# A change to a kernel

A Trainium2 kernel in raw Bass. Each change is traced through the code before it is run; then its result is given, and at the end why.

## The inputs

From the reference program:

~~~python
D_MODEL = 2048
BATCH = 1
SEQ = 256
DEPTH = 2
D_MIX = D_MODEL
ATTN_HEAD_DIM = 64
ATTN_Q_HEADS = (D_MIX // 2) // ATTN_HEAD_DIM
ATTN_KV_HEADS = ATTN_Q_HEADS // 8
ATTN_Q_WIDTH = ATTN_Q_HEADS * ATTN_HEAD_DIM
ATTN_KV_WIDTH = ATTN_KV_HEADS * ATTN_HEAD_DIM
WINDOW = 128
ATTN_BLOCK = WINDOW
ROPE_THETA = 10000.0
HGRN_HEAD_DIM = 128
HGRN_HEADS = (D_MIX // 4) // HGRN_HEAD_DIM
HGRN_WIDTH = HGRN_HEADS * HGRN_HEAD_DIM
MLSTM_HEAD_DIM = 128
MLSTM_HEADS = (D_MIX // 4) // MLSTM_HEAD_DIM
MLSTM_WIDTH = MLSTM_HEADS * MLSTM_HEAD_DIM
MLSTM_CONV = 4
CHUNK = 64
IN_SIZES = (ATTN_Q_WIDTH, ATTN_KV_WIDTH, ATTN_KV_WIDTH,
            HGRN_WIDTH, HGRN_WIDTH, HGRN_WIDTH, HGRN_WIDTH,
            2 * MLSTM_WIDTH, MLSTM_WIDTH, MLSTM_WIDTH, MLSTM_HEADS, MLSTM_HEADS)
IN_DIM = sum(IN_SIZES)
MIX_OUT = ATTN_Q_WIDTH + HGRN_WIDTH + MLSTM_WIDTH
PEER_HEADS = 8
PEER_NKEYS = 128
PEER_EXPERTS = PEER_NKEYS * PEER_NKEYS
PEER_TOPK = 16
PEER_KEY_DIM = 256
TINY = 1e-30
def setup_inputs(seed: int = 0) -> dict:
    key = jax.random.key(seed)
    ks = jax.random.split(key, 17)
    def nrm(k, shape, scale):
        return jax.random.normal(k, shape, jnp.float32) * scale
    return {
        'x': nrm(ks[0], (BATCH, SEQ, D_MODEL), 1.0),
        'norm_mix': 1.0 + nrm(ks[1], (DEPTH, D_MODEL), 0.02),
        'w_in': nrm(ks[2], (DEPTH, D_MODEL, IN_DIM), D_MODEL ** -0.5),
        'w_out': nrm(ks[3], (DEPTH, MIX_OUT, D_MODEL), MIX_OUT ** -0.5),
        'attn_sinks': nrm(ks[4], (DEPTH, ATTN_Q_HEADS), 0.5),
        'hgrn_lb_logits': nrm(ks[5], (DEPTH, HGRN_WIDTH), 0.5),
        'hgrn_out_norm': 1.0 + nrm(ks[6], (DEPTH, HGRN_WIDTH), 0.02),
        'mlstm_conv': nrm(ks[7], (DEPTH, MLSTM_CONV, 2 * MLSTM_WIDTH), MLSTM_CONV ** -0.5),
        'mlstm_i_bias': nrm(ks[8], (DEPTH, MLSTM_HEADS), 0.1),
        'mlstm_f_bias': jnp.linspace(3.0, 6.0, MLSTM_HEADS, dtype=jnp.float32)[None, :]
                        + nrm(ks[9], (DEPTH, MLSTM_HEADS), 0.1),
        'norm_ffn': 1.0 + nrm(ks[10], (DEPTH, D_MODEL), 0.02),
        'peer_query': nrm(ks[11], (DEPTH, D_MODEL, PEER_HEADS * PEER_KEY_DIM), D_MODEL ** -0.5),
        'peer_sub_keys': nrm(ks[12], (DEPTH, 2, PEER_HEADS, PEER_NKEYS, PEER_KEY_DIM // 2),
                             (PEER_KEY_DIM // 2) ** -0.5),
        'peer_u': nrm(ks[13], (DEPTH, PEER_EXPERTS, D_MODEL), D_MODEL ** -0.5),
        'peer_v': nrm(ks[14], (DEPTH, PEER_EXPERTS, D_MODEL), PEER_TOPK ** -0.5),
        'norm_final': 1.0 + nrm(ks[15], (D_MODEL,), 0.02),
    }
def setup_inputs(seed=0):
    import zlib
    import numpy as np
    out = dict(_drawn_inputs(seed))
    spreads = {}
    factors = {'attn_sinks': 4.618,
     'hgrn_out_norm': 3.004,
     'mlstm_i_bias': 22.761,
     'norm_final': 7.534,
     'norm_ffn': 2.808}
    for name, (base, spread) in spreads.items():
        noise = np.random.default_rng([zlib.crc32(name.encode()), seed]).standard_normal(out[name].shape)
        drawn = base * np.exp(spread * noise) if base else spread * noise
        out[name] = jnp.asarray(drawn.astype(out[name].dtype))
    for name, factor in factors.items():
        out[name] = (out[name] * factor).astype(out[name].dtype)
    return out
~~~

## The kernel

This version passes the check below. Parts that the changes do not touch are left out, as marked.

~~~python
from contextlib import ExitStack
import numpy as np
import concourse.bass as bass
from concourse import mybir
ALU = mybir.AluOpType
ACT = mybir.ActivationFunctionType
F32 = mybir.dt.float32
F32R = mybir.dt.float32r
U32 = mybir.dt.uint32
I32 = mybir.dt.int32
AX_X = mybir.AxisListType.X
P = 128
SEQ, D, DEPTH = 256, 2048, 2
NB = SEQ // P
NC = D // P
EPS, NEG, TINY = 1e-6, -1e30, 1e-30
DH, NQ, NKV = 64, 16, 2
NH = 4
CONV = 4
HEADS, NKEYS, TOPK = 8, 128, 16
EXPERTS = NKEYS * NKEYS
FLOOR = 2.0 ** -60
COLS = dict(qa=0, ka=1024, va=1152, qh=1280, fh=1792, ih=2304, gh=2816, qkm=3328, vm=4352, om=4864, gates=5376)
SLABS = [("fh", COLS["fh"], 512), ("qh", COLS["qh"], 512), ("kv", COLS["ka"], 256 + 2 * NH), ("qa0", 0, 512),
# ... lines 25 to 30 stand in the diff
IN_PIECES, PIECES = 4 * NS, 4 * (NS + NO)
RAWS, HIS, LOS = 2, 3, 2
# ... lines 33 to 40 left out
GROUPS = HEADS * NB
RING = 4
# ... lines 43 to 47 left out
CONST = {}
# ... lines 49 to 66 left out
    half = DH // 2
# ... lines 68 to 71 left out
    a, _ = CONST["pick"]
# ... lines 73 to 77 left out
    def __init__(self, sem, per_layer, start=0):
        self.sem, self.per_layer, self.start = sem, per_layer, start
    def upto(self, layer, n):
        return layer * self.per_layer + (n + self.start)
def trunk(nc, x, norm_mix, w_in, w_out, attn_sinks, hgrn_lb_logits, hgrn_out_norm, mlstm_conv, mlstm_i_bias,
          mlstm_f_bias, norm_ffn, peer_query, peer_sub_keys, peer_u, peer_v, norm_final, consts, out):
    with ExitStack() as ctx:
        def sb(name, shape, dt=F32):
            return ctx.enter_context(nc.sbuf_tensor(name, shape, dt))
        def signal(name, per_layer, start=0):
            return Signal(ctx.enter_context(nc.semaphore(name)), per_layer, start)
        cst = sb("cst", [P, NCONST])
        xs = sb("xs", [P, NB, D])
        hn = sb("hn", [P, NB, D])
# ... lines 92 to 94 left out
        lo = [sb(f"lo{i}", [P, QC * 512]) for i in range(LOS)]
        keysT = sb("keysT", [P, 2 * HEADS, NKEYS])
        gain = sb("gain", [P, D])
        work = sb("work", [P, 4 * NC * 256])
        PS = ctx.enter_context(nc.psum_tensor("PS", [P, 8, 512], F32))
        ones = sb("ones", [P, P])
        diag = sb("diag", [P, RING, P])
# ... lines 102 to 107 left out
        qp_odd = sb("qp_odd", [P, 2 * SEQ])
# ... lines 109 to 111 left out
        ss = sb("ss", [P, NB])
        ssq = sb("ssq", [P, NB, NO])
        rms = sb("rms", [P, NB])
        rstd = sb("rstd", [P, NB])
# ... lines 116 to 120 left out
        gnat = sb("gnat", [P, NB, 2 * NH])
# ... lines 122 to 135 left out
        ident = const("ident")
# ... lines 137 to 139 left out
        silq = region(0, 1024).rearrange("p (h t) -> p h t", h=NH)
        kk = region(1024, 1024).rearrange("p (h t) -> p h t", h=NH)
        cum = region(2048, 1024).rearrange("p (h t) -> p h t", h=NH)
# ... lines 143 to 146 left out
        kvraw = region(8704, 512).rearrange("p (b n) -> p b n", b=NB)
        qraw = region(9216, 2048).rearrange("p (b n) -> p b n", b=NB)
        cin = region(11264, 2048).rearrange("p (m t) -> p m t", m=2 * NH)
        cout = region(13312, 2048).rearrange("p (m t) -> p m t", m=2 * NH)
        vh = keysT[:, 8:16, :].rearrange("p a n -> p (a n)").rearrange("p (b n) -> p b n", b=NB)
# ... lines 152 to 160 left out
        gsilu = region(10240, 1024).rearrange("p (b n) -> p b n", b=NB)
        vaug = region(15360, 1024).rearrange("p (b h n) -> p b h n", b=NB, h=NH)
# ... lines 163 to 165 left out
        om_sig = region(5120, 1024).rearrange("p (b n) -> p b n", b=NB)
# ... lines 167 to 169 left out
        keys = region(0, D).rearrange("p (a n) -> p a n", a=2 * HEADS)
        ffn_gain = region(D, D)
# ... lines 172 to 177 stand in the diff
        topif = tk[:, 64:96].rearrange("p (s k) -> p s k", s=2)
# ... lines 179 to 193 left out
        def pair(j):
            return PS[:, 2 * (j % 2):2 * (j % 2) + 2, :]
# ... lines 196 to 206 left out
        def bank(i, n=1):
            return PS[:, i:i + n, :].rearrange("p b n -> p (b n)")
        const_loaded = signal("const_loaded", 0)
        consts_loaded = signal("consts_loaded", 0)
        x_loaded = [signal(f"x_loaded{b}", 0) for b in range(NB)]
        gain_loaded = signal("gain_loaded", 2 * 16)
        gain_used = signal("gain_used", 1, start=1)
        small_loaded = signal("small_loaded", 4 * 16)
        hgain_loaded = signal("hgain_loaded", 16)
# ... lines 216 to 220 left out
        pieces_used = signal("pieces_used", PIECES, start=1)
# ... lines 222 to 224 left out
        wq_lo_ready = signal("wq_lo_ready", QPIECES, start=1)
# ... lines 226 to 234 stand in the diff
        turned_dve = signal("turned_dve", 3 * 8)
        turned_act = signal("turned_act", 3 * 8)
        setup_turned = signal("setup_turned", 0)
        logits_ready = signal("logits_ready", 0)
# ... lines 239 to 245 stand in the diff
        level_exp = signal("level_exp", NL + 1)
# ... lines 247 to 296 left out
        vidx_ready = signal("vidx_ready", GROUPS, start=1)
# ... lines 298 to 306 left out
        sum_taken = signal("sum_taken", GROUPS, start=1)
        stored = signal("stored", 0)
        waits = {e: signal(f"waits_{e}", 0) for e in ("sp", "pe", "dve", "pool")}
        block = ctx.enter_context(nc.Block())
        def stop_until(engine, name, sem, value):
            engine.wait_ge(sem, value)
            engine.sem_inc(waits[name].sem, 1)
        def layer_of(t, l):
            return t[l:l + 1]
        @block.sync
# ... lines 317 to 324 stand in the diff
                    mat, c0, n = (w_in, SLABS[j][1], SLABS[j][2]) if j < NS else (w_out, (j - NS) * 512, 512)
                    if p >= RAWS:
                        stop_until(sp, "sp", lo_ready.sem, lo_ready.upto(l, p - RAWS + 1))
                    dst = landing(p)[:, 0:QC * n].rearrange("p (c n) -> p c n", c=QC)
                    src = layer_of(mat, l)[:, q * QC * P:(q + 1) * QC * P, :].rearrange("a (c p) n -> p (a c) n", p=P)
                    m = n if j != KV else 2 * P
                    sp.dma_start(dst[:, :, 0:m], src[:, :, c0:c0 + m]).then_inc(second_loaded.sem if p == 1 else raw_loaded[p % RAWS].sem, 16)
# ... lines 332 to 342 stand in the diff
                sp.dma_start(sinks[:], layer_of(attn_sinks, l).partition_broadcast(P)).then_inc(small_loaded.sem, 16)
                sp.dma_start(gate_bias[:, :, 0:NH], layer_of(mlstm_i_bias, l).partition_broadcast(P)).then_inc(small_loaded.sem, 16)
# ... lines 345 to 352 stand in the diff
                stop_until(sp, "sp", mixed.sem, mixed.upto(l, 2))
# ... lines 354 to 367 left out
                stop_until(sp, "sp", lo_ready.sem, lo_ready.upto(l, PIECES - 1))
                load_query(QP)
                for j in range(QP + 1, QPIECES):
                    stop_until(sp, "sp", wq_lo_ready.sem, wq_lo_ready.upto(l, j))
                    load_query(j)
            stop_until(sp, "sp", vidx_ready.sem, vidx_ready.upto(DEPTH, 0))
# ... lines 374 to 379 left out
        def _(pe):
# ... lines 381 to 389 left out
            def turn_mix(l, f):
                g, b = mix_tile(f)
                if l > 0 and f == 0:
                    pe.wait_ge(top_taken.sem, top_taken.upto(l, 0))
                if b == 1:
                    pe.wait_ge(turned_dve.sem, turned_dve.upto(l, f - 3))
                pe.wait_ge(normed.sem, normed.upto(l, g // 2 + 1 if b == 0 else 3 + g))
                transposed(f, hn, g, b)
# ... lines 398 to 401 left out
            def project(l, p):
                j, q = p // 4, p % 4
                name, _, n = SLABS[j] if j < NS else ("w_out", 0, 512)
# ... lines 405 to 407 left out
                dst = pair(j)
                for i in range(QC):
                    c = QC * q + i
                    first, last = c == 0, c == NC - 1
# ... lines 412 to 416 left out
                    else:
                        for b in range(NB):
# ... lines 419 to 424 stand in the diff
                    stop_until(pe, "pe", small_loaded.sem, small_loaded.upto(l, 4 * 16))
                    pe.transpose(PS[:, 7, 0:CONV * 2 * NH], conv_rows[:], ident[0:CONV * 2 * NH, 0:CONV * 2 * NH]).then_inc(conv_turned.sem, 1)
# ... lines 427 to 506 left out
                def spread_m():
                    pe.wait_ge(attn_taken.sem, attn_taken.upto(l, NBATCH))
                    a, _ = CONST["pick"]
# ... lines 510 to 517 left out
                def m_scores(i):
# ... lines 519 to 521 left out
                    for j in range(2):
                        h = 2 * i + j
                        pe.matmul(PS[:, base + j, 0:SEQ], cout[:, NH + h, 0:P], cout[:, h, :], start=True, stop=True)
                        mm = pe.matmul(PS[:, base + j, SEQ:SEQ + P], cout[:, NH + h, P:SEQ], cout[:, h, P:SEQ], start=True, stop=True)
# ... lines 526 to 532 stand in the diff
                                w = mp[:, h, b * P:(b + 1) * P] if kb == 0 else mp[:, h, SEQ:SEQ + P]
                                pe.matmul(PS[:, 4 + b, h * P:(h + 1) * P], w, vaug[:, kb, h, :], start=(kb == 0), stop=(kb == b))
# ... lines 535 to 582 left out
                steps[IN_PIECES] = lambda: turn_mixed(2)
                steps[IN_PIECES + 1] = lambda: turn_mixed(3)
# ... lines 585 to 598 stand in the diff
                    for i in range(4):
                        c = 4 * g + i
                        t = pe.transpose(PS[:, slab_bank(g, b), i * P:(i + 1) * P], hn[:, b, c * P:(c + 1) * P], ident)
                    t.then_inc(turned.sem, 1)
                def turn_slab(g):
# ... lines 604 to 606 left out
                    for b in range(NB):
                        if g > 0:
                            pe.wait_ge(turned_dve.sem, turned_dve.upto(l, 16 + NB * (g - 1) + b + 1))
                        turn_block(g, b)
                def turn_last(b):
# ... lines 612 to 622 stand in the diff
                        pe.wait_ge(turned_dve.sem, turned_dve.upto(l, 8 + NB * (p % 4 + 1)))
                    project(l, p)
                    steps.get(p, nothing)()
                    if p == IN_PIECES + 5:
                        pe.wait_ge(keys_loaded.sem, keys_loaded.upto(l, 2 * HEADS * 16))
# ... lines 628 to 737 left out
                for k in range(TOPK):
# ... lines 739 to 746 stand in the diff
                act.wait_ge(turned.sem, n + 1)
                act.activation(hT[0][:, 4 * g:4 * g + 4, b * P:(b + 1) * P].bitcast(F32R),
                               bank(4 + f % 4).rearrange("p (c t) -> p c t", c=4), ACT.Copy).then_inc(turned_act.sem, 1)
            def take_mix(l, fs):
                for f in fs:
                    take_tile(turned.upto(l, f), f, *mix_tile(f))
            def round_piece(l, p):
                act.wait_ge(*landed(l, p))
                if p >= HIS:
                    act.wait_ge(pieces_used.sem, pieces_used.upto(l, p - HIS + 1))
                elif p == 0:
                    act.wait_ge(query_done.sem, query_done.upto(l, 0))
                act.activation(hi[p % HIS][:, 0:width(p)].bitcast(F32R), landing(p)[:, 0:width(p)], ACT.Copy
                               ).then_inc(hi_ready.sem, 1)
# ... lines 761 to 775 stand in the diff
                    done[0] = max(done[0], n)
                def drain(j):
                    round_to(4 * j + 6)
# ... lines 779 to 807 stand in the diff
                    act.wait_ge(level_diff.sem, level_diff.upto(l, i + 1))
# ... lines 809 to 815 left out
                def batch_exps(n):
# ... lines 817 to 821 left out
                    for i in range(nh):
                        h = h0 + i
                        a = act.activation(pr[:, i, :], pr[:, i, :], ACT.Exp, bias=nmx[:, b, h:h + 1], scale=DH ** -0.5,
                                           accum_out=rowsum[:, b, h:h + 1])
                    a.then_inc(exped.sem, 1)
# ... lines 827 to 832 stand in the diff
                act.activation(cum, cum, ACT.Ln)
                act.activation(wts[0], wts[0], ACT.Ln, scale=1.0 / FLOOR).then_inc(ln_ready.sem, 1)
# ... lines 835 to 849 left out
                round_to(26)
# ... lines 851 to 860 stand in the diff
                batch_exps(5)
                act.wait_ge(conved.sem, conved.upto(l, 4))
                act.activation(cout, cout, ACT.Silu).then_inc(silued.sem, 1)
# ... lines 864 to 965 left out
                def diagonals(h, b, ks, last=False):
                    g = h * NB + b
                    if ks[0] == 0:
                        act.wait_ge(act_ready.sem, l * GROUPS + g + 1)
                    for k in ks:
                        n = k // 2 if last else k
                        act.wait_ge(v_free.sem, v_free.upto(l, g * TOPK + n - RING + 1))
                        act.activation(diag[:, n % RING, :], ident, ACT.Copy, scale=act_k[:, b, k:k + 1]).then_inc(diag_ready.sem, 1)
# ... lines 974 to 1004 left out
                if l + 1 < DEPTH:
                    round_piece(l + 1, 0)
# ... lines 1007 to 1030 stand in the diff
            for l in range(DEPTH):
                def row(table, idx, dst, free, count, loaded):
# ... lines 1033 to 1079 left out
        def _(dve):
            def bc(ap, shape):
                return ap.to_broadcast(shape)
# ... lines 1083 to 1112 left out
            def variance(b, stage):
                dve.wait_ge(sumsq_ready.sem, stage)
                if b is not None and b == 1:
                    dve.tensor_reduce(ss[:, 1:2], ssq[:, 1:2, :], AX_X, ALU.add)
                    dve.drain()
                cols = slice(0, NB) if b is None else slice(b, b + 1)
                dve.tensor_scalar(ss[:, cols], ss[:, cols], 1.0 / D, EPS, ALU.mult, ALU.add).then_inc(var_ready.sem, 1)
            def invert(b, stage):
                cols = slice(0, NB) if b is None else slice(b, b + 1)
# ... lines 1122 to 1127 stand in the diff
                for a in range(0, D, n):
                    dve.scalar_tensor_tensor(out=hn[:, b, a:a + n], in0=xs[:, b, a:a + n], scalar=rstd[:, b:b + 1], in1=gain[:, a:a + n],
                                             op0=ALU.mult, op1=ALU.mult).then_inc(normed.sem, 1)
                if b == 1:
                    dve.drain().then_inc(gain_used.sem, 1)
# ... lines 1133 to 1136 left out
            def take_mix(l, fs):
                for f in fs:
                    take_tile(turned_act.upto(l, f), f, *mix_tile(f))
            def split_piece(l, p):
                dve.wait_ge(hi_ready.sem, hi_ready.upto(l, p + 1))
                if p >= LOS:
# ... lines 1143 to 1161 stand in the diff
                    done[0] = max(done[0], n)
                split_to(3)
                if l == 0:
                    dve.wait_ge(consts_loaded.sem, 16)
# ... lines 1166 to 1169 left out
                dve.wait_ge(conv_turned.sem, conv_turned.upto(l, 1))
# ... lines 1171 to 1176 stand in the diff
                    dve.tensor_scalar(cum[:, h, :], cum[:, h, :], lb[:, 1, h:h + 1], lb[:, 0, h:h + 1], ALU.mult, ALU.add)
# ... lines 1178 to 1219 left out
                def take_level(i):
# ... lines 1221 to 1236 left out
                        dve.tensor_copy(hsc[:, 2], PS[:, 6, :].rearrange("p (h t) -> p h t", h=NH))
# ... lines 1238 to 1246 stand in the diff
                        difference(i + 1)
                        take_level(i)
                    if i == NL - 1:
                        dve.wait_ge(drained.sem, drained.upto(l, 3))
                        dve.tensor_tensor(gnat[:], gnat[:], bc(gate_bias[:], [P, NB, 2 * NH]), ALU.add).then_inc(gates_nat.sem, 1)
# ... lines 1252 to 1334 left out
                def take_attended(n):
# ... lines 1336 to 1338 left out
                    dve.tensor_tensor(hn[:, b, h0 * DH:(h0 + nh) * DH].rearrange("p (h d) -> p h d", h=nh),
# ... lines 1340 to 1346 stand in the diff
                    for j in range(CONV):
                        s = CONV - 1 - j
                        for m in tiles:
# ... lines 1350 to 1352 left out
                            else:
                                dve.scalar_tensor_tensor(out=cout[:, m, s:], in0=cin[:, m, 0:SEQ - s], scalar=w,
# ... lines 1355 to 1365 stand in the diff
                split_to(40)
# ... lines 1367 to 1397 left out
                ym = hn[:, :, 1536:2048]
# ... lines 1399 to 1405 stand in the diff
                dve.wait_ge(hgrn_sq.sem, hgrn_sq.upto(l, 1))
                dve.tensor_reduce(hss[:], osq, AX_X, ALU.add)
                dve.drain()
                dve.tensor_scalar(hss[:], hss[:], 1.0 / P, EPS, ALU.mult, ALU.add).then_inc(hgrn_var.sem, 1)
# ... lines 1410 to 1421 left out
                dve.drain().then_inc(mixed.sem, 1)
# ... lines 1423 to 1429 stand in the diff
                take_mixed(2)
# ... lines 1431 to 1443 left out
                def take_out(o):
                    cols = slice(o * 512, (o + 1) * 512)
# ... lines 1446 to 1451 left out
                def take_last(b):
                    cols = slice((NO - 1) * 512, D)
# ... lines 1454 to 1573 left out
                def activate(h, b):
                    dve.drain().then_inc(dotted.sem, 1)
                    dve.wait_ge(gelued.sem, l * GROUPS + h * NB + b + 1)
                    dve.tensor_tensor(act_k[:, b, :], act_k[:, b, :], gate[:, b, :], ALU.mult).then_inc(act_ready.sem, 1)
                def take_sum(h, b):
# ... lines 1579 to 1590 stand in the diff
                    dve.scalar_tensor_tensor(out=r, in0=urow[n % RING], scalar=act_k[:, NB - 1, 2 * n + 1:2 * n + 2], in1=r,
                                             op0=ALU.mult, op1=ALU.add)
                    dve.drain().then_inc(u_free.sem, 1)
# ... lines 1594 to 1631 left out
                activate(HEADS - 1, 1)
# ... lines 1633 to 1662 stand in the diff
    import numpy as _np
# ... lines 1664 to 1677 left out
~~~

## The check

Each version is built for the chip and then run in the instruction-level simulator with its race detector on. The run must end, and the outputs must be finite and agree with the reference within bounds. A version can fail by a data race, a semaphore race, a deadlock, NaN or inf, wrong values, a read of memory that it has not written, or a refusal by the build. The simulator fills memory that was never written with NaN and refuses most reads of bytes that still belong to an earlier tile.

## Change 1, to the kernel above

~~~diff
--- before.py
+++ after.py
@@ -25,6 +25,9 @@
          ("qa1", 512, 512), ("qkm0", COLS["qkm"], 512), ("qkm1", COLS["qkm"] + 512, 512),
          ("ih", COLS["ih"], 512), ("vm", COLS["vm"], 512), ("gh", COLS["gh"], 512), ("om", COLS["om"], 512)]
 NS = len(SLABS)
+ROWS_SCALED = ["fh", "qh", "qkm0", "qkm1"]
+DRAINED = [name for name, _, _ in SLABS if name not in ("qkm0", "qkm1")]
+ND = len(DRAINED)
 KV = [name for name, _, _ in SLABS].index("kv")
 NO = D // 512
 QC = NC // 4
@@ -172,6 +175,7 @@
         squares = region(2 * D, 2 * D).rearrange("p (b n) -> p b n", b=NB)
         first_raw = region(RING * D, QP * D).rearrange("p (c n) -> p c n", c=NC)
         qpT = [gain[:, 0:2 * SEQ], qp_odd[:]]
+        rstd_row = qp_odd[:, 0:SEQ]
         tk = gain[:, 512:2048]
         topv = tk[:, 0:32].rearrange("p (s k) -> p s k", s=2)
         topi = tk[:, 32:64].bitcast(U32).rearrange("p (s k) -> p s k", s=2)
@@ -226,9 +230,9 @@
         keys_loaded = signal("keys_loaded", 2 * HEADS * 16)
         x0_final = signal("x0_final", 1)
         x1_final = signal("x1_final", NO)
-        sumsq_ready = signal("sumsq_ready", 3, start=1)
-        var_ready = signal("var_ready", 3, start=1)
-        std_ready = signal("std_ready", 3, start=1)
+        sumsq_ready = signal("sumsq_ready", 3, start=2)
+        var_ready = signal("var_ready", 2, start=1)
+        std_ready = signal("std_ready", 2, start=1)
         normed = signal("normed", 2 + NO)
         slab_ready = signal("slab_ready", NO - 1)
         turned = signal("turned", 3 * 8)
@@ -239,7 +243,11 @@
         logits_exped = signal("logits_exped", 0)
         conv_turned = signal("conv_turned", 1)
         conv_ready = signal("conv_ready", 1)
-        drained = signal("drained", NS)
+        drained = signal("drained", ND)
+        rstd_diag = signal("rstd_diag", 1)
+        rstd_spread = signal("rstd_spread", 1)
+        rstd_laid = signal("rstd_laid", 1)
+        scaled = signal("scaled", len(ROWS_SCALED))
         ln_args = signal("ln_args", 1)
         ln_ready = signal("ln_ready", 1)
         level_diff = signal("level_diff", NL + 1)
@@ -317,8 +325,10 @@
         def _(sp):
             sp.dma_start(lb_rows[:], hgrn_lb_logits.rearrange("l (h p) -> (l h) p", p=P)).then_inc(const_loaded.sem, 16)
             sp.dma_start(cst[:, 0:P], consts[:, 0:P]).then_inc(const_loaded.sem, 16)
+            sp.dma_start(gain[:].unsqueeze(1), layer_of(norm_mix, 0).partition_broadcast(P)).then_inc(gain_loaded.sem, 16)
             for b in range(NB):
-                sp.dma_start(xs[:, b, :], x[0, b * P:(b + 1) * P, :]).then_inc(x_loaded[b].sem, 16)
+                for a in range(0, D, D // 2):
+                    sp.dma_start(xs[:, b, a:a + D // 2], x[0, b * P:(b + 1) * P, a:a + D // 2]).then_inc(x_loaded[b].sem, 16)
             for l in range(DEPTH):
                 def load_piece(p):
                     j, q = p // 4, p % 4
@@ -332,11 +342,14 @@
                     if j == KV:
                         g = COLS["gates"]
                         sp.dma_start(dst[:, :, m:n], src[:, :, g:g + 2 * NH]).then_inc(raw_loaded[p % RAWS].sem, 16)
-                stop_until(sp, "sp", vidx_ready.sem, vidx_ready.upto(l, 0))
-                sp.dma_start(gain[:].unsqueeze(1), layer_of(norm_mix, l).partition_broadcast(P)).then_inc(gain_loaded.sem, 16)
+                if l > 0:
+                    stop_until(sp, "sp", vidx_ready.sem, vidx_ready.upto(l, 0))
+                    sp.dma_start(gain[:].unsqueeze(1), layer_of(norm_mix, l).partition_broadcast(P)).then_inc(gain_loaded.sem, 16)
                 stop_until(sp, "sp", wq_lo_ready.sem, wq_lo_ready.upto(l, 0))
                 load_piece(0)
                 if l == 0:
+                    sp.wait_ge(turned.sem, turned.upto(l, 4))
+                    load_piece(1)
                     sp.dma_start(cst[:, P:], consts[:, P:]).then_inc(consts_loaded.sem, 16)
                 stop_until(sp, "sp", small_used.sem, small_used.upto(l, 0))
                 sp.dma_start(conv_rows[:], layer_of(mlstm_conv, l).rearrange("a j (m p) -> (a j m) p", p=P)).then_inc(small_loaded.sem, 16)
@@ -345,8 +358,9 @@
                 sp.dma_start(gate_bias[:, :, NH:2 * NH], layer_of(mlstm_f_bias, l).partition_broadcast(P)).then_inc(small_loaded.sem, 16)
                 sp.dma_start(hgain, layer_of(hgrn_out_norm, l).partition_broadcast(P)).then_inc(hgain_loaded.sem, 16)
                 load_piece(2)
-                stop_until(sp, "sp", turned.sem, turned.upto(l, 4))
-                load_piece(1)
+                if l > 0:
+                    stop_until(sp, "sp", turned.sem, turned.upto(l, 4))
+                    load_piece(1)
                 stop_until(sp, "sp", gain_used.sem, gain_used.upto(l, 1))
                 for p in range(3, IN_PIECES + 4):
                     load_piece(p)
@@ -419,6 +433,17 @@
                             mm = products(dst[:, b, 0:n], [x[:, c, b * P:(b + 1) * P] for x in h], [x[:, i, :] for x in w], first, last)
                 mm.then_inc(pieces_used.sem, 1)
             for l in range(DEPTH):
+                def slab_free(j):
+                    name = SLABS[j][0]
+                    if name in ROWS_SCALED:
+                        pe.wait_ge(scaled.sem, scaled.upto(l, ROWS_SCALED.index(name) + 1))
+                    else:
+                        pe.wait_ge(drained.sem, drained.upto(l, DRAINED.index(name) + 1))
+                def spread_rstd():
+                    pe.wait_ge(rstd_diag.sem, rstd_diag.upto(l, 1))
+                    for b in range(NB):
+                        mm = pe.matmul(PS[:, 6, b * P:(b + 1) * P], ones[:], diag[:, b, :], start=True, stop=True)
+                    mm.then_inc(rstd_spread.sem, 1)
                 def nothing():
                     pass
                 def conv_weights():
@@ -526,7 +551,7 @@
                     mm.then_inc(m_scored.sem, 1)
                 def m_attend():
                     pe.wait_ge(m_weighted.sem, m_weighted.upto(l, 1))
-                    pe.wait_ge(drained.sem, drained.upto(l, 9))
+                    slab_free(8)
                     for b in range(NB):
                         for h in range(NH):
                             for kb in range(b + 1):
@@ -585,14 +610,22 @@
                 if l == 0:
                     for f in range(4):
                         turn_mix(0, f)
-                for f in range(4, 8):
-                    turn_mix(l, f)
-                pe.wait_ge(turned_dve.sem, turned_dve.upto(l, 8))
-                if l == 0:
-                    pe.wait_ge(consts_loaded.sem, 16)
+                def conv_step():
+                    pe.wait_ge(turned_dve.sem, turned_dve.upto(l, 8))
+                    conv_weights()
+                steps[0] = nothing
+                steps[1] = conv_step
+                steps[2] = spread_rstd
                 for p in range(IN_PIECES):
+                    if p < 2:
+                        for f in range(4 + 2 * p, 6 + 2 * p):
+                            turn_mix(l, f)
+                    if p < 4:
+                        pe.wait_ge(turned_dve.sem, turned_dve.upto(l, 5 + p))
+                    if l == 0 and p == 8:
+                        pe.wait_ge(consts_loaded.sem, 16)
                     if p % 4 == 0 and p >= 8:
-                        pe.wait_ge(drained.sem, drained.upto(l, p // 4 - 1))
+                        slab_free(p // 4 - 2)
                     project(l, p)
                     steps.get(p, nothing)()
                 def turn_block(g, b):
@@ -612,11 +645,11 @@
                     pe.wait_ge(last_ready.sem, last_ready.upto(l, b + 1))
                     pe.wait_ge(turned_dve.sem, turned_dve.upto(l, 16 + NB * (NO - 1)))
                     turn_block(NO - 1, b)
-                pe.wait_ge(drained.sem, drained.upto(l, NS - 1))
+                slab_free(NS - 2)
                 for p in range(IN_PIECES, PIECES):
                     o = p // 4 - NS
                     if p % 4 == 0 and o == 1:
-                        pe.wait_ge(drained.sem, drained.upto(l, NS))
+                        slab_free(NS - 1)
                     if p % 4 == 0 and o >= 2:
                         pe.wait_ge(out_taken.sem, out_taken.upto(l, o - 1))
                     if o == 0:
@@ -739,8 +772,8 @@
                     sum_rows(HEADS - 1, 0, k)
                 for k in range(0, TOPK, 2):
                     sum_rows(HEADS - 1, 1, k, last=True)
-                    if l + 1 < DEPTH and k in (6, 8, 10, 12):
-                        turn_mix(l + 1, (k - 6) // 2)
+                    if l + 1 < DEPTH and k in (4, 6, 8, 10):
+                        turn_mix(l + 1, (k - 4) // 2)
         @block.scalar
         def _(act):
             def take_tile(n, f, g, b):
@@ -761,15 +794,33 @@
             act.wait_ge(logits_ready.sem, 1)
             act.activation(lb_all[:, 0].rearrange("p l h -> p (l h)"), lb_all[:, 0].rearrange("p l h -> p (l h)"), ACT.Exp
                            ).then_inc(logits_exped.sem, 1)
+            def square_sums(l, b):
+                if l == 0:
+                    act.wait_ge(x_loaded[b].sem, 32)
+                if b == 0 or l == 0:
+                    unread = squares[:, b, :] if l == 0 else lo[1][:].bitcast(F32R)
+                    a = act.activation(unread, xs[:, b, :], ACT.Square, accum_out=ss[:, b:b + 1])
+                else:
+                    for o in range(NO):
+                        act.wait_ge(x1_final.sem, x1_final.upto(l - 1, o + 1))
+                        a = act.activation(squares[:, 1, o * 512:(o + 1) * 512], xs[:, b, o * 512:(o + 1) * 512], ACT.Square,
+                                           accum_out=ssq[:, b, o:o + 1])
+                a.then_inc(sumsq_ready.sem, 1)
+            def root(stage):
+                act.wait_ge(var_ready.sem, stage)
+                act.activation(rms[:], ss[:], ACT.Sqrt).then_inc(std_ready.sem, 1)
             act.activation(rms[:], ones[:, 0:NB], ACT.Sqrt)
-            act.wait_ge(x_loaded[0].sem, 16)
-            act.activation(hn[:, 0, :], xs[:, 0, :], ACT.Square, accum_out=ss[:, 0:1]).then_inc(sumsq_ready.sem, 1)
-            act.wait_ge(var_ready.sem, 1)
-            act.activation(rms[:], ss[:], ACT.Sqrt).then_inc(std_ready.sem, 1)
+            take_mix(0, range(5))
             round_piece(0, 0)
-            take_mix(0, range(8))
+            take_mix(0, range(5, 6))
+            square_sums(0, 0)
+            square_sums(0, 1)
+            round_piece(0, 1)
+            take_mix(0, range(6, 8))
+            root(1)
+            round_piece(0, 2)
             for l in range(DEPTH):
-                done = [1 if l == 0 else 2]
+                done = [3]
                 def round_to(n):
                     for p in range(done[0], n):
                         round_piece(l, p)
@@ -779,29 +830,29 @@
                     act.wait_ge(pieces_used.sem, pieces_used.upto(l, 4 * (j + 1)))
                     name = SLABS[j][0]
                     p = pair(j)
-                    pt = p.rearrange("p b (m t) -> p (b m) t", m=2)
+                    both = lambda f: [f(b) for b in range(NB)][-1]
+                    if name in ROWS_SCALED:
+                        act.wait_ge(scaled.sem, scaled.upto(l, ROWS_SCALED.index(name) + 1))
                     if name == "fh":
-                        act.activation(cum, pt, ACT.Sigmoid)
-                        a = act.activation(kk, pt, ACT.Sigmoid, scale=-1.0)
+                        act.activation(kk, cum, ACT.Sigmoid, scale=-1.0)
+                        a = act.activation(cum, cum, ACT.Sigmoid)
                     elif name == "qh":
-                        a = act.activation(silq, pt, ACT.Silu)
+                        a = act.activation(silq, silq, ACT.Silu)
                     elif name in ("qa0", "qa1"):
                         c = 512 * int(name[2])
-                        a = act.activation(qraw[:, :, c:c + 512], p, ACT.Copy)
+                        a = both(lambda b: act.activation(qraw[:, b, c:c + 512], p[:, b, :], ACT.Copy, scale=rstd[:, b:b + 1]))
                     elif name == "kv":
-                        act.activation(gnat[:], p[:, :, 256:256 + 2 * NH], ACT.Copy)
-                        a = act.activation(kvraw, p[:, :, 0:256], ACT.Copy)
-                    elif name in ("qkm0", "qkm1"):
-                        m = 4 * int(name[3])
-                        a = act.activation(cin[:, m:m + 4, :], pt, ACT.Copy)
+                        both(lambda b: act.activation(gnat[:, b, :], p[:, b, 256:256 + 2 * NH], ACT.Copy, scale=rstd[:, b:b + 1]))
+                        a = both(lambda b: act.activation(kvraw[:, b, :], p[:, b, 0:256], ACT.Copy, scale=rstd[:, b:b + 1]))
                     elif name == "ih":
-                        a = act.activation(vh, p, ACT.Copy)
+                        a = both(lambda b: act.activation(vh[:, b, :], p[:, b, :], ACT.Copy, scale=rstd[:, b:b + 1]))
                     elif name == "vm":
-                        a = act.activation(vaug.rearrange("p b h n -> p b (h n)"), p, ACT.Copy)
+                        va = vaug.rearrange("p b h n -> p b (h n)")
+                        a = both(lambda b: act.activation(va[:, b, :], p[:, b, :], ACT.Copy, scale=rstd[:, b:b + 1]))
                     elif name == "gh":
-                        a = act.activation(gsilu, p, ACT.Silu)
+                        a = both(lambda b: act.activation(gsilu[:, b, :], p[:, b, :], ACT.Silu, scale=rstd[:, b:b + 1]))
                     else:
-                        a = act.activation(om_sig, p, ACT.Sigmoid)
+                        a = both(lambda b: act.activation(om_sig[:, b, :], p[:, b, :], ACT.Sigmoid, scale=rstd[:, b:b + 1]))
                     a.then_inc(drained.sem, 1)
                 def level_exps(i):
                     round_to(LEVEL_STEP[i] + 1)
@@ -827,6 +878,9 @@
                     round_to(28 + 2 * n)
                     act.wait_ge(probs_turned.sem, probs_turned.upto(l, n + 1))
                     act.activation(probsT, bank(4, 2), ACT.Copy).then_inc(probs_taken.sem, 1)
+                round_to(5)
+                act.wait_ge(rstd_spread.sem, rstd_spread.upto(l, 1))
+                act.activation(rstd_row, PS[:, 6, 0:SEQ], ACT.Copy).then_inc(rstd_laid.sem, 1)
                 drain(0)
                 round_to(7)
                 act.wait_ge(ln_args.sem, ln_args.upto(l, 1))
@@ -851,10 +905,8 @@
                 act.wait_ge(qk_turned.sem, qk_turned.upto(l, 3))
                 act.activation(kT.rearrange("p k t -> p (k t)"), bank(4), ACT.Copy).then_inc(qk_taken_act.sem, 1)
                 batch_exps(0)
-                drain(5)
                 batch_exps(1)
                 batch_exps(2)
-                drain(6)
                 batch_exps(3)
                 batch_exps(4)
                 drain(7)
@@ -1007,24 +1059,31 @@
                 diagonals(HEADS - 1, 0, range(8, TOPK))
                 gelu(HEADS - 1, 1)
                 diagonals(HEADS - 1, 1, range(0, 8, 2), last=True)
-                act.activation(rms[:], ones[:, 0:NB], ACT.Sqrt)
-                act.wait_ge(x0_final.sem, x0_final.upto(l, 1))
-                act.activation(hn[:, 0, :], xs[:, 0, :], ACT.Square, accum_out=ss[:, 0:1]).then_inc(sumsq_ready.sem, 1)
-                act.wait_ge(var_ready.sem, var_ready.upto(l, 2))
-                act.activation(rms[:, 0:1], ss[:, 0:1], ACT.Sqrt).then_inc(std_ready.sem, 1)
-                diagonals(HEADS - 1, 1, range(8, TOPK, 2), last=True)
                 if l + 1 < DEPTH:
-                    take_mix(l + 1, range(4))
-                for o in range(NO):
-                    cols = slice(o * 512, (o + 1) * 512)
-                    act.wait_ge(x1_final.sem, x1_final.upto(l, o + 1))
-                    a = act.activation(hn[:, 1, cols], xs[:, 1, cols], ACT.Square, accum_out=ssq[:, 1, o:o + 1])
-                a.then_inc(sumsq_ready.sem, 1)
-                act.wait_ge(var_ready.sem, var_ready.upto(l, 3))
-                act.activation(rms[:, 1:2], ss[:, 1:2], ACT.Sqrt).then_inc(std_ready.sem, 1)
-                if l + 1 < DEPTH:
-                    take_mix(l + 1, range(4, 8))
+                    act.activation(rms[:], ones[:, 0:NB], ACT.Sqrt)
+                    act.wait_ge(x0_final.sem, x0_final.upto(l, 1))
+                    square_sums(l + 1, 0)
+                    diagonals(HEADS - 1, 1, range(8, TOPK, 2), last=True)
+                    take_mix(l + 1, range(6))
                     round_piece(l + 1, 1)
+                    round_piece(l + 1, 2)
+                    take_mix(l + 1, range(6, 8))
+                    square_sums(l + 1, 1)
+                    root(var_ready.upto(l, 2))
+                else:
+                    act.activation(rms[:], ones[:, 0:NB], ACT.Sqrt)
+                    act.wait_ge(x0_final.sem, x0_final.upto(l, 1))
+                    act.activation(hn[:, 0, :], xs[:, 0, :], ACT.Square, accum_out=ss[:, 0:1]).then_inc(sumsq_ready.sem, 1)
+                    act.wait_ge(var_ready.sem, var_ready.upto(l, 2))
+                    act.activation(rms[:, 0:1], ss[:, 0:1], ACT.Sqrt).then_inc(std_ready.sem, 1)
+                    diagonals(HEADS - 1, 1, range(8, TOPK, 2), last=True)
+                    for o in range(NO):
+                        cols = slice(o * 512, (o + 1) * 512)
+                        act.wait_ge(x1_final.sem, x1_final.upto(l, o + 1))
+                        a = act.activation(hn[:, 1, cols], xs[:, 1, cols], ACT.Square, accum_out=ssq[:, 1, o:o + 1])
+                    a.then_inc(sumsq_ready.sem, 1)
+                    act.wait_ge(var_ready.sem, var_ready.upto(l, 3))
+                    act.activation(rms[:, 1:2], ss[:, 1:2], ACT.Sqrt).then_inc(std_ready.sem, 1)
         @block.gpsimd
         def _(pool):
             tables = {"u": peer_u.rearrange("l e d -> (l e) d"), "v": peer_v.rearrange("l e d -> (l e) d")}
@@ -1122,6 +1181,13 @@
                 dve.wait_ge(std_ready.sem, stage)
                 dve.reciprocal(rstd[:, cols], rms[:, cols])
                 dve.drain()
+            def weigh_inputs(l, b, o, n):
+                cols = slice(o * n, (o + 1) * n)
+                dve.tensor_tensor(hn[:, b, cols], xs[:, b, cols], gain[:, cols], ALU.mult).then_inc(normed.sem, 1)
+            def lay_rstd():
+                for b in range(NB):
+                    d = dve.tensor_scalar(diag[:, b, :], ident, rstd[:, b:b + 1], None, ALU.mult)
+                d.then_inc(rstd_diag.sem, 1)
             def normalise(l, b):
                 dve.wait_ge(gain_loaded.sem, gain_loaded.upto(l, 16))
                 n = D // 2 if b == 0 else 512
@@ -1143,19 +1209,35 @@
                     dve.wait_ge(pieces_used.sem, pieces_used.upto(l, p - LOS + 1))
                 dve.tensor_tensor(lo[p % LOS][:, 0:width(p)].bitcast(F32R), landing(p)[:, 0:width(p)], hi[p % HIS][:, 0:width(p)],
                                   ALU.subtract).then_inc(lo_ready.sem, 1)
-            dve.wait_ge(x_loaded[0].sem, 16)
-            dve.wait_ge(x_loaded[1].sem, 16)
-            dve.tensor_tensor_reduce(hn[:, 1, :], xs[:, 1, :], xs[:, 1, :], 1.0, 0.0, ALU.mult, ALU.add, ss[:, 1:2])
-            dve.drain()
-            variance(None, 1)
+            dve.wait_ge(gain_loaded.sem, gain_loaded.upto(0, 16))
+            for o in range(2):
+                dve.wait_ge(x_loaded[0].sem, 16 * (o + 1))
+                weigh_inputs(0, 0, o, D // 2)
+            take_mix(0, range(2))
+            dve.wait_ge(x_loaded[1].sem, 32)
+            weigh_inputs(0, 1, 0, 512)
+            take_mix(0, range(2, 4))
+            weigh_inputs(0, 1, 1, 512)
+            take_mix(0, range(4, 5))
+            split_piece(0, 0)
+            take_mix(0, range(5, 6))
+            weigh_inputs(0, 1, 2, 512)
+            weigh_inputs(0, 1, 3, 512)
+            dve.drain().then_inc(gain_used.sem, 1)
+            split_piece(0, 1)
+            take_mix(0, range(6, 8))
+            variance(None, 2)
             invert(None, 1)
-            normalise(0, 0)
-            normalise(0, 1)
-            take_mix(0, range(4))
-            split_piece(0, 0)
-            take_mix(0, range(4, 8))
+            lay_rstd()
+            split_piece(0, 2)
             for l in range(DEPTH):
-                done = [1 if l == 0 else 2]
+                done = [3]
+                def scale_rows(name, dst):
+                    j = [n for n, _, _ in SLABS].index(name)
+                    dve.wait_ge(pieces_used.sem, pieces_used.upto(l, 4 * (j + 1)))
+                    dve.tensor_tensor(dst, pair(j).rearrange("p b (m t) -> p (b m) t", m=2),
+                                      bc(rstd_row.unsqueeze(1), [P, 4, SEQ]), ALU.mult).then_inc(scaled.sem, 1)
+                    dve.drain()
                 def split_to(n):
                     for p in range(done[0], n):
                         split_piece(l, p)
@@ -1171,6 +1253,8 @@
                 dve.tensor_copy(conv_w[:].rearrange("p j m -> p (j m)"), PS[:, 7, 0:CONV * 2 * NH]).then_inc(conv_ready.sem, 1)
                 dve.drain()
                 split_to(6)
+                dve.wait_ge(rstd_laid.sem, rstd_laid.upto(l, 1))
+                scale_rows("fh", cum)
                 dve.wait_ge(drained.sem, drained.upto(l, 1))
                 dve.tensor_tensor(kk, kk, bc(lb[:, 1, :].unsqueeze(2), [P, NH, SEQ]), ALU.mult)
                 for h in range(NH):
@@ -1238,9 +1322,9 @@
                     dve.drain().then_inc(level_taken.sem, 1)
                 dve.memset(kk_w, 0.0)
                 difference(0)
-                split_to(9)
+                split_to(10)
+                scale_rows("qh", silq)
                 dve.wait_ge(drained.sem, drained.upto(l, 2))
-                split_to(10)
                 for i in range(NL + 1):
                     weigh(i)
                     if i < NL:
@@ -1340,7 +1424,6 @@
                                       PS[:, 4, 0:nh * DH].rearrange("p (h d) -> p h d", h=nh),
                                       bc(rinv[:, b, h0:h0 + nh].unsqueeze(2), [P, nh, DH]), ALU.mult).then_inc(attn_taken.sem, 1)
                 def convolve(i):
-                    dve.wait_ge(drained.sem, drained.upto(l, 6 + i // 2))
                     tiles = (2 * i, 2 * i + 1)
                     for m in tiles:
                         dve.memset(cout[:, m, 0:CONV - 1], 0.0)
@@ -1355,11 +1438,14 @@
                                                          in1=cout[:, m, s:], op0=ALU.mult, op1=ALU.add)
                         d = dve.drain()
                     d.then_inc(conved.sem, 1)
+                scale_rows("qkm0", cin[:, 0:4, :])
                 soft(0)
                 for n in range(NBATCH):
                     take_probs(n)
                     if n + 1 < NBATCH:
                         soft(n + 1)
+                    if n == 1:
+                        scale_rows("qkm1", cin[:, 4:8, :])
                     if 1 <= n < 5:
                         convolve(n - 1)
                     take_attended(n)
@@ -1399,7 +1485,7 @@
                 dve.tensor_tensor(ym.rearrange("p b (h n) -> p b h n", h=NH), PS[:, 4:6, :].rearrange("p b (h n) -> p b h n", h=NH),
                                   bc(den[:].unsqueeze(3), [P, NB, NH, P]), ALU.mult)
                 dve.drain().then_inc(m_taken.sem, 1)
-                dve.wait_ge(drained.sem, drained.upto(l, 10))
+                dve.wait_ge(drained.sem, drained.upto(l, ND - 1))
                 dve.wait_ge(hgain_loaded.sem, hgain_loaded.upto(l, 16))
                 dve.tensor_tensor(gsilu, gsilu, bc(hgain, [P, NB, 512]), ALU.mult)
                 split_to(44)
@@ -1423,7 +1509,7 @@
                 split_to(45)
                 take_mixed(1)
                 split_to(46)
-                dve.wait_ge(drained.sem, drained.upto(l, NS))
+                dve.wait_ge(drained.sem, drained.upto(l, ND))
                 dve.tensor_tensor(ym, ym, om_sig, ALU.mult)
                 dve.drain().then_inc(mixed.sem, 1)
                 dve.drain().then_inc(small_used.sem, 1)
@@ -1579,12 +1665,12 @@
                     dve.wait_ge(v_free.sem, v_free.upto(l, (h * NB + b + 1) * TOPK))
                     dve.tensor_tensor(xs[:, b, :], xs[:, b, :], bank(0, 4), ALU.add)
                     return dve.drain().then_inc(sum_taken.sem, 1)
-                def take_last_sum():
+                def take_last_sum(o):
                     dve.wait_ge(v_free.sem, v_free.upto(l, V_ROWS))
-                    for o in range(NO):
-                        r = xs[:, NB - 1, o * 512:(o + 1) * 512]
-                        dve.tensor_tensor(r, r, bank(o), ALU.add).then_inc(x1_final.sem, 1)
-                    dve.drain().then_inc(sum_taken.sem, 1)
+                    r = xs[:, NB - 1, o * 512:(o + 1) * 512]
+                    dve.tensor_tensor(r, r, bank(o), ALU.add).then_inc(x1_final.sem, 1)
+                    if o == NO - 1:
+                        dve.drain().then_inc(sum_taken.sem, 1)
                 def add_row(n):
                     dve.wait_ge(u_loaded[n % RING].sem, u_turn(l, GROUPS, n))
                     r = xs[:, NB - 1, :]
@@ -1633,30 +1719,48 @@
                 take_sum(HEADS - 1, 0)
                 dve.drain().then_inc(x0_final.sem, 1)
                 dve.tensor_scalar(layer_base[:], layer_base[:], float(EXPERTS), None, ALU.add)
-                add_row(0)
-                add_row(1)
-                variance(0, sumsq_ready.upto(l, 2))
-                add_row(2)
-                invert(0, std_ready.upto(l, 2))
-                normalise(l + 1, 0)
-                add_row(3)
-                add_row(4)
                 if l + 1 < DEPTH:
-                    take_mix(l + 1, range(0, 1))
-                add_row(5)
-                if l + 1 < DEPTH:
-                    take_mix(l + 1, range(1, 2))
-                add_row(6)
-                add_row(7)
-                take_last_sum()
-                if l + 1 < DEPTH:
+                    dve.wait_ge(gain_loaded.sem, gain_loaded.upto(l + 1, 16))
+                    add_row(0)
+                    weigh_inputs(l + 1, 0, 0, D // 2)
+                    weigh_inputs(l + 1, 0, 1, D // 2)
+                    for n in range(1, 6):
+                        add_row(n)
+                    take_mix(l + 1, range(0, 2))
+                    add_row(6)
                     take_mix(l + 1, range(2, 4))
-                variance(1, sumsq_ready.upto(l, 3))
-                invert(1, std_ready.upto(l, 3))
-                normalise(l + 1, 1)
-                if l + 1 < DEPTH:
-                    take_mix(l + 1, range(4, 8))
+                    add_row(7)
+                    for o in range(NO):
+                        take_last_sum(o)
+                        dve.drain()
+                        weigh_inputs(l + 1, 1, o, 512)
+                        if o == 2:
+                            take_mix(l + 1, range(4, 5))
+                    dve.drain().then_inc(gain_used.sem, 1)
+                    take_mix(l + 1, range(5, 6))
                     split_piece(l + 1, 1)
+                    split_piece(l + 1, 2)
+                    take_mix(l + 1, range(6, 8))
+                    dve.wait_ge(sumsq_ready.sem, sumsq_ready.upto(l, 3))
+                    dve.tensor_reduce(ss[:, 1:2], ssq[:, 1:2, :], AX_X, ALU.add)
+                    dve.drain()
+                    dve.tensor_scalar(ss[:], ss[:], 1.0 / D, EPS, ALU.mult, ALU.add).then_inc(var_ready.sem, 1)
+                    invert(None, std_ready.upto(l, 2))
+                    lay_rstd()
+                else:
+                    add_row(0)
+                    add_row(1)
+                    variance(0, sumsq_ready.upto(l, 2))
+                    add_row(2)
+                    invert(0, std_ready.upto(l, 2))
+                    normalise(l + 1, 0)
+                    for n in range(3, 2 * RING):
+                        add_row(n)
+                    for o in range(NO):
+                        take_last_sum(o)
+                    variance(1, sumsq_ready.upto(l, 3))
+                    invert(1, std_ready.upto(l, 3))
+                    normalise(l + 1, 1)
 _INS = ["x", "norm_mix", "w_in", "w_out", "attn_sinks", "hgrn_lb_logits", "hgrn_out_norm", "mlstm_conv", "mlstm_i_bias",
         "mlstm_f_bias", "norm_ffn", "peer_query", "peer_sub_keys", "peer_u", "peer_v", "norm_final"]
 def kernel(**inputs):
~~~

### Trace

1. Hunks in order.
 - Tables: `ROWS_SCALED` (fh, qh, qkm0, qkm1), `DRAINED` and `ND`. NS is 11, so ND is 9.
 - `rstd_row` is named over `qp_odd[:, 0:SEQ]`.
 - Signals: `sumsq_ready` start=2, `var_ready` and `std_ready` 2 per layer, `drained` ND per layer, new `rstd_diag`, `rstd_spread`, `rstd_laid`, `scaled`.
 - SP: first gain load moved forward, each x block in two DMAs on `x_loaded[b]`, layer 0 piece 1 earlier.
 - PE: `slab_free`, `spread_rstd` into bank 6, f=4..7 interleaved with pieces 0 and 1, next-layer turns at k=4,6,8,10.
 - ACT: `square_sums`, `root`, drains scaled by `rstd`, qkm drains removed, tail reordered.
 - DVE: `weigh_inputs`, `lay_rstd`, `scale_rows`, qkm wait removed from `convolve`, `take_last_sum(o)`, new tail.

2. Tables. SLABS indices are fh0 qh1 kv2 qa0 3 qa1 4 qkm0 5 qkm1 6 ih7 vm8 gh9 om10. DRAINED counts are fh1 qh2 kv3 qa0 4 qa1 5 ih6 vm7 gh8 om9. The old `drained.upto(l, 9)` in `m_attend` was vm, and `slab_free(8)` is vm, count 7. DVE's gh wait becomes ND-1=8 and om becomes 9. The wait for ih is `slab_free(p // 4 - 2)` at p=36, count 6.

3. Norm counters. `sumsq_ready`: layer 0 opens with two increments from `square_sums(0, 0)` and `(0, 1)`, matching `variance(None, 2)`. The FFN stage is upto(0,1)=3. The tail adds two, reaching upto(0,3)=5. Layer 1 FFN is 6, then 7 and 8. `var_ready`: 1, FFN 2, tail root at 3, layer 1 FFN 4, final 5 and 6. `std_ready` is the same. The counts agree.

4. Can PE project before its tiles are split? Tiles f=0..3 are block 0 and f=4..7 block 1. Piece 0 turns f=4,5 and waits for `turned_dve` 5, meaning f=4 is taken. Piece 1 turns 6,7 and waits for 6. Pieces 2 and 3 wait for 7 and 8. Quarter p needs tiles p and 4+p, so the operands are ready. Normed counts are 2 for block 0 and 3..6 for block 1, against `3 + g`.

5. Bank 6. The transposed tile f=6 uses 4+6%4=6, and DVE has taken it before piece 2 (count 7). `spread_rstd` follows project(2) and writes columns 0..255 with ones.T @ diag, which gives rstd along the free axis. Both matmuls carry start=True and nothing accumulates afterwards. ACT reads after `rstd_spread`. Later HGRN work depends on the scaled fh, which follows `rstd_laid`. Bank 7 for the conv weights is guarded by `turned_dve` 8 in `conv_step`.

6. Who writes `rstd_row` and `diag` before use? DVE drains in `invert`, then writes diag 0 and 1. In the layer 1 tail this comes after `v_free` reached V_ROWS, so PE no longer reads the ring. ACT copies to `qp_odd` in the input phase, before the query phase. ACT's per-partition `rstd` operands come after its `rstd_spread` wait, ordered behind DVE through PE.

7. Tail overlap. Does project(1, 0) write banks 0-1 while DVE still reads them? It needs `turned_dve` 5, which `take_mix(l + 1, range(4, 5))` gives after o=2, and banks 0 and 1 are read at o=0 and 1. Closed. `take_last_sum(o)` is followed by `dve.drain()` before `weigh_inputs` reads xs.

8. Scratch. `square_sums(1, 0)` writes `lo[1]`. `split_piece(1, 1)` writes it after `hi_ready` from `round_piece(l + 1, 1)`, later on ACT's FIFO. `squares[:, 1, :]` is work 6144..8191, written after `x1_final`, when the last added rows and v rows have been consumed. No overlap is visible.

9. Progress in layer 0. SP waits for `turned` 4 before piece 1, and those tiles need only x block 0, gain and the two loads on `const_loaded`, which are issued earlier. ACT rounds piece 0 after f=4, takes f=5, sums squares, then rounds piece 1. DVE's order is 4, split 0, 5, weigh 2 and 3, split 1, 6 and 7. PE turns 6 and 7 after project(0), which needs only split 0. No cycle appears in the printed lines.

10. The x loads. SP now issues `for a in range(0, D, D // 2): sp.dma_start(xs[:, b, a:a + D // 2], ...).then_inc(x_loaded[b].sem, 16)` with no wait between them, so two DMAs of 16 share one semaphore per block. DVE waits `x_loaded[0].sem, 16 * (o + 1)`. At o=0 the value is 16 and the reader takes columns 0..1023. Must value 16 mean the first half has landed?

11. Each DMA reaches 16 through separate per-engine increments. The Trainium skill's DMA page says that two in-flight DMAs sharing a semaphore can satisfy the first one's threshold with early increments of the second, and advises one semaphore per in-flight transfer. With 128 partitions k is 16: for example 15 increments of the first and 1 of the second make 16 while part of the first half is missing. The same page says completion is not FIFO per issuing engine, so the shared SP queue does not close it. The gain wait before it concerns another semaphore. Nothing orders the second DMA's increments after DVE's wait at 16.

12. Other shared counters for contrast. `x_loaded[1]` is waited at 32 by DVE, and ACT waits 32 for both blocks; both are full totals. `small_loaded` is waited at 64, all four loads. `gain_loaded` gets its next load only after the earlier use. `second_loaded` keeps out-of-turn piece 1 off the raw semaphores. Only the partial wait at 16 is ambiguous.

13. Weighing. Arithmetic, banks and counters hold in the printed lines. The one fault found is the partial wait on `x_loaded[0]` at 16, met at the very start of the run and independent of later schedules. It would be reported as a wait that different increments can meet; the unordered read of `xs` is its consequence. The remaining doubt is whether the detector treats DMAs of one queue as ordered. The forecast is a semaphore race.

Verdict before the run: it fails with a semaphore race (chance of passing: 30 in 100).

### Result

The version failed with a semaphore race.

~~~text
SemaphoreRace: DVE (I-11735) waits for semaphore $102 x_loaded0 >= 16, which can be met by SP (I-55) (incremented it to 16) and also by SP (I-56) (incremented it to 32): on hardware the wait may pass after either.
~~~

## Trying a fix

Steps 10 and 11 found this fault. SP (I-55) and SP (I-56) are the two half loads of block 0, both on $102 x_loaded0, and DVE (I-11735) is its wait at 16. The first half needs its own semaphore; block 1 is awaited only at its total of 32.

~~~diff
--- before.py
+++ after.py
@@ -214,4 +214,5 @@
         consts_loaded = signal("consts_loaded", 0)
         x_loaded = [signal(f"x_loaded{b}", 0) for b in range(NB)]
+        x_first = signal("x_first", 0)
         gain_loaded = signal("gain_loaded", 2 * 16)
         gain_used = signal("gain_used", 1, start=1)
@@ -329,5 +330,6 @@
             for b in range(NB):
                 for a in range(0, D, D // 2):
-                    sp.dma_start(xs[:, b, a:a + D // 2], x[0, b * P:(b + 1) * P, a:a + D // 2]).then_inc(x_loaded[b].sem, 16)
+                    half_loaded = x_first if b == 0 and a == 0 else x_loaded[b]
+                    sp.dma_start(xs[:, b, a:a + D // 2], x[0, b * P:(b + 1) * P, a:a + D // 2]).then_inc(half_loaded.sem, 16)
             for l in range(DEPTH):
                 def load_piece(p):
@@ -797,5 +799,7 @@
             def square_sums(l, b):
                 if l == 0:
-                    act.wait_ge(x_loaded[b].sem, 32)
+                    if b == 0:
+                        act.wait_ge(x_first.sem, 16)
+                    act.wait_ge(x_loaded[b].sem, 16 if b == 0 else 32)
                 if b == 0 or l == 0:
                     unread = squares[:, b, :] if l == 0 else lo[1][:].bitcast(F32R)
@@ -1212,5 +1216,5 @@
             dve.wait_ge(gain_loaded.sem, gain_loaded.upto(0, 16))
             for o in range(2):
-                dve.wait_ge(x_loaded[0].sem, 16 * (o + 1))
+                dve.wait_ge((x_first, x_loaded[0])[o].sem, 16)
                 weigh_inputs(0, 0, o, D // 2)
             take_mix(0, range(2))
~~~

Each half of block 0 now has one DMA, one semaphore and a full wait at 16, so no other increment can meet either wait. ACT waits for both halves before it squares the block. One semaphore is added, and a left-out user of `x_loaded` is unlikely. The larger risk is a second fault behind this early one, in the reordered tail or in split schedules that stand in left-out lines. Chance of passing: 66 in 100.

The patched version passed the check.

The run confirms that separate semaphores for block 0's halves clear the report and that no second fault hid behind it in the simulator; the patched version was not run on a chip. The patch cures the fault: both halves stay in flight together, and DVE still starts on the first alone. It gives up one more semaphore. Block 1's two loads still share `x_loaded[1]`, safely, since both of its waits take the total of 32. That nothing left out uses `x_loaded` was a guess.

## Why change 1 failed

The deciding rule is on the DMA page of the Trainium skill: each SDMA engine that a load uses, here 16 for 128 partitions, posts its own +1, and completion is not FIFO per issuing engine. A wait below the total of two loads in flight therefore proves neither. Before the change, each block was one DMA.

A chip could be harmed: `weigh_inputs(0, 0, 0, D // 2)` may multiply bytes of `xs` that have not landed, and that product in `hn` is what PE transposes. No chip was run.

The trace in hindsight. Steps 10 and 11 decided it, with the right pair, wait and count; step 12 rightly separated the full waits at 32 from the partial one. The result settles the doubt of step 13 for this wait: the detector does not treat the increments of these two DMAs of one SP queue as ordered.

Step 6 is false in "In the layer 1 tail this comes after `v_free` reached V_ROWS": `lay_rstd()` stands under `if l + 1 < DEPTH` with DEPTH 2, so it runs in the tail of layer 0, for layer 1.

Steps 3 (the FFN stages), 8 (the uses of the work regions) and 12 (later `gain_loaded` loads) rested partly on left-out lines. The patched version passed, so the simulator found no fault there.

To carry over. When one DMA is split into several on the same semaphore, check every wait below the full total. It proves that the parts it counts have landed only if the other parts' increments are ordered after the wait, or after the increments that the wait counts. Where the parts must be in flight together, give each its own semaphore and wait for its full count, or share one and wait only for the full total.
